# A change to a kernel

A Trainium2 kernel in raw Bass. Each change is traced through the code before it is run; then its result is given, and at the end why.

## The inputs

From the reference program:

~~~python
D_MODEL = 1024
BATCH = 1
SEQ = 256
DEPTH = 2
N_A = DEPTH // 2
N_B = DEPTH - N_A
D_FF = 2816
D_RNN = 1280
N_GATE_BLOCKS = 5
GATE_BW = D_RNN // N_GATE_BLOCKS
CONV_WIDTH = 4
LRU_C = 8.0
N_HEADS = 16
HEAD_DIM = D_MODEL // N_HEADS
DILATION_PAIRS = ((128, 1), (512, 4), (2048, 16))
N_GROUPS = len(DILATION_PAIRS)
DEEPNORM_ALPHA = float((2 * DEPTH) ** 0.25)
DEEPNORM_BETA = float((8 * DEPTH) ** -0.25)
LN_EPS = 1e-5
NEG_INF = -1e30
N_META = 16
CHUNK = 128
PAD = (-N_META) % CHUNK
RET_HEADS = 4
RET_DK = 48
RET_DV = 96
RET_QK = RET_HEADS * RET_DK
RET_W = RET_HEADS * RET_DV
POOL_WINDOWS = (2, 4, 8, 16)
POOL_GROUP = 64
POOL_W = len(POOL_WINDOWS) * POOL_GROUP
FOX_HEADS = 6
FOX_DH = 64
FOX_W = FOX_HEADS * FOX_DH
D_MIX = RET_W + POOL_W + FOX_W
IN_SPLITS = (RET_QK, RET_QK, RET_W, RET_W, POOL_W, FOX_W, FOX_W, FOX_W, FOX_HEADS)
D_IN = sum(IN_SPLITS)
D_FF_2 = -(-8 * D_MODEL // (3 * 256)) * 256
ROPE_BASE = 10000.0
NEG_INF_2 = -1e30
def setup_inputs(seed=0):
    out = dict(first_inputs(seed))
    for name, value in second_inputs(seed + 1).items():
        if name != "x":
            out[name + "_2"] = value
    return out
def setup_inputs(seed=0):
    import zlib
    import numpy as np
    out = dict(_drawn_inputs(seed))
    spreads = {}
    factors = {'rg_conv_b': 5.294,
     'rg_gate_b': 8.0,
     'ln_emb_g_2': 5.212,
     'ln_emb_b_2': 5.05,
     'ret_gn_g_2': 8.0,
     'ln1_g_2': 3.87,
     'ln1_b_2': 3.765,
     'ln2_g_2': 4.111,
     'ln2_b_2': 3.903}
    for name, (base, spread) in spreads.items():
        noise = np.random.default_rng([zlib.crc32(name.encode()), seed]).standard_normal(out[name].shape)
        drawn = base * np.exp(spread * noise) if base else spread * noise
        out[name] = __import__('jax').numpy.asarray(drawn.astype(out[name].dtype))
    for name, factor in factors.items():
        out[name] = (out[name] * factor).astype(out[name].dtype)
    return out
~~~

## The kernel

This version passes the check below. Parts that the changes do not touch are left out, as marked.

~~~python
import numpy as np
import concourse.bass as bass
from concourse import mybir
P = 128
D = 1024
KD = D // P
SEQ = 256
META = 16
TOK = SEQ + META
FF = 2816
KF = FF // P
HALF_F = KF // 2
# ... lines 13 to 29 left out
TOKEN_TILES = (slice(0, P), slice(P, SCORES))
# ... lines 31 to 110 left out
def build(nc, x_in, meta_in, par_in, con_in, bias_in, con2_in, poolw_in, weights, out):
# ... lines 112 to 121 left out
    def place(name, free, dtype=fp32):
        t = nc.alloc_sbuf_tensor_at(name, [P, *free], dtype, offset=cursor[0])
        cursor[0] += -(-4 * int(np.prod(free)) // 32) * 32
# ... lines 125 to 141 left out
    ident, ones_d, of_head = con[:, 0:P], con[:, P:2 * P], con[:, 2 * P:3 * P]
# ... lines 143 to 145 left out
    sums = place("sums", [2, TOK])
# ... lines 147 to 153 left out
    prod = place("prod", [2, TOK])
# ... lines 155 to 218 left out
    rot = place("rot", [4, TOK])
    assert cursor[0] <= hlo_at + KF * TOK * 4
    cursor[0] = rot_at
    sqh = place("sqh", [RET_TILES, TOK])
    cursor[0] = rot_in_at
    vr_tok = place("vr_tok", [3, RET_HEADS * RET_DV])
    assert cursor[0] <= rot_at
    psum = nc.psum_tensor("psum", [P, 8, 512], fp32)
    ps = psum.__enter__()
    sems = []
    def sem(name):
        s = nc.semaphore(name)
        sems.append(s)
        return s.__enter__()
    x_landed = [sem(f"x_landed{i}") for i in range(2)]
    par_landed = sem("par_landed")
    inputs_in = sem("inputs_in")
    zeros = sem("zeros")
    bias_landed = sem("bias_landed")
    con2_landed = sem("con2_landed")
    raw_landed = [sem(f"raw_landed{i}") for i in range(SLOTS)]
    w_hi_done = sem("w_hi_done")
    w_lo_done = sem("w_lo_done")
    chunk_used = sem("chunk_used")
    acc_free = sem("acc_free")
    x_hi_done = sem("x_hi_done")
    x_ready = sem("x_ready")
    ax_done = sem("ax_done")
    gate_done = sem("gate_done")
    small_out = sem("small_out")
    gate_whole = sem("gate_whole")
    up_whole = sem("up_whole")
    prod_done = sem("prod_done")
    half_added = sem("half_added")
    h_hi_done = sem("h_hi_done")
    h_ready = sem("h_ready")
    mean_done = sem("mean_done")
    shift_done = sem("shift_done")
# ... lines 257 to 262 stand in the diff
    value_means = sem("value_means")
    stat_done = sem("stat_done")
    msq_done = sem("msq_done")
    sq_done = sem("sq_done")
    var_ready = sem("var_ready")
    std_done = sem("std_done")
    rstd_done = sem("rstd_done")
    spread = sem("spread")
    xn_done = sem("xn_done")
    y_done = sem("y_done")
    out_landed = sem("out_landed")
    dve_step = sem("dve_step")
    act_step = sem("act_step")
    ser_e = sem("ser_e")
    spc_done = sem("spc_done")
    u_raw = sem("u_raw")
    pad_zero = sem("pad_zero")
    conv_done = sem("conv_done")
    u_hi_done = sem("u_hi_done")
    u_ready = sem("u_ready")
    tanh_done = sem("tanh_done")
    iu_done = sem("iu_done")
    dec_done = sem("dec_done")
    a2_done = sem("a2_done")
    v_arg = sem("v_arg")
    v_root = sem("v_root")
    gelu_done = sem("gelu_done")
    rg_prod = sem("rg_prod")
    rg_hi = sem("rg_hi")
    rg_ready = sem("rg_ready")
    vT_done = sem("vT_done")
    v_copied = sem("v_copied")
    round_scored = sem("round_scored")
    round_biased = sem("round_biased")
    scored = sem("scored")
    biased = sem("biased")
    nmax_done = sem("nmax_done")
    probs = sem("probs")
# ... lines 301 to 344 left out
            full = start
        for s in range(SLOTS * full, count):
            body(s // SLOTS, s % SLOTS)
    def at(st, i, j):
        return SLOTS * i + (st.n0 + j), (st.n0 + j) % SLOTS, i + (st.n0 + j) // SLOTS
    def ahead(st, i, j):
        cols = st.cols
        if isinstance(i, int) and SLOTS * i + j + AHEAD >= st.chunks:
            if st.next is None:
                return None
            cols = st.next.cols
        return *at(st, i, j + AHEAD), cols
    def early_split(st, i, j):
        return (st.name == "o" or st.name.startswith("mixo")) and isinstance(i, int) and SLOTS * i + j < 2
    norms = [("out0", SEQ, "x"), ("rg_out", SEQ, "x"), ("out1", SEQ, "x"), ("out2", SEQ, "x"),
             ("o", SEQ, "x"), ("out3", SEQ, "y"), ("emb", TOK, "x"), ("mixo0", TOK, "x"),
             ("out4", TOK, "x"), ("mixo1", SEQ, "x"), ("out5", SEQ, "y")]
    norm_no = {name: n for n, (name, _, _) in enumerate(norms)}
    version, versions = {"start": 0}, 1
    for name, _, kind in norms:
        if kind == "x":
            version[name] = versions
            versions += 1
    tok0 = lambda T: TOK - T
    x_of = {}
    now = "start"
    for st in stages:
        x_of[st.name] = version[now]
        if st.name in norm_no:
            now = st.name if st.name in version else "emb"
    tokens = {st.name: SEQ if st.n0 < by_name["mix0"].n0 or st.n0 > by_name["mix1"].n0 else TOK for st in stages}
    h_at = lambda st: META if st.name == "mixo1" else 0
    token_starts = lambda T: [tok0(T) + min(t * P, T - P) for t in range(-(-T // P))]
    two_banks = lambda s: s % 2
    round_bank = lambda n, e: 2 + 2 * (n % 2) + e
    mix_evicted = lambda st, kind, n: st.u0 + MIX_SLOT[kind, n] + 1
    decayed = lambda h: s_fox[:, h, 0:KEYS_ALL] if h < 2 else pT_fox[:, h - 2, :]
# ... lines 382 to 387 stand in the diff
    acc = lambda bank, T: ps[:, bank, 0:T]
    two_parts = lambda st: st.name[:-1] in ("in", "out") and tokens[st.name] == SEQ
    part = lambda bank, n: ps[:, bank, SEQ * n:SEQ * (n + 1)]
    halves_added = {f: sum(KD - 1 for g in range(f) if tokens[f"out{g}"] == SEQ) for f in range(6)}
    pairs_apart = {f: sum(KF for g in range(f) if tokens[f"in{g}"] == SEQ) for f in range(6)}
    h_base = [KF * f for f in range(6)]
    @block.sync
    def _(sp):
        def load(st, i, j, first=False):
            n, slot, _ = at(st, i, j)
            if not first:
                sp.wait_ge(w_lo_done, n - SLOTS + 1)
            sp.dma_start(raw[slot][:, 0:st.cols], weights[st.name][SLOTS * i + j]).then_inc(raw_landed[slot], 16)
        for st in stages:
            start = 0
            if st.n0 == 0:
                for j in range(SLOTS):
                    load(st, 0, j, first=True)
                    if j < 2:
                        half = slice(KD // 2 * j, KD // 2 * (j + 1))
                        sp.dma_start(r[:, half, META:TOK], x_in[:, half, :]).then_inc(x_landed[j], 16)
                    if j == 1:
                        sp.dma_start(par[:, :], par_in).then_inc(par_landed, 16)
                sp.dma_start(con[:, :], con_in).then_inc(inputs_in, 16)
                sp.dma_start(r[:, :, 0:META], meta_in).then_inc(inputs_in, 16)
                start = 1
            if st.name == "in1":
                sp.wait_ge(rg_ready, len(H_PARTS))
                sp.dma_start(dist[:, :, :], bias_in).then_inc(bias_landed, 16)
            if st.name == "in3":
                sp.wait_ge(at_ready, PAIRS)
                for j in range(SLOTS):
                    load(st, 0, j)
                    part = slice(N_B * j // SLOTS, N_B * (j + 1) // SLOTS)
                    sp.dma_start(con2[:, part], con2_in[:, part]).then_inc(con2_landed, 16)
                sp.dma_start(poolw[:, :, :, ], poolw_in).then_inc(con2_landed, 16)
                start = 1
            full = st.chunks // SLOTS
# ... lines 426 to 438 left out
    def _(pe):
        def products(slot, tile, hi, lo, bank, T, start, stop, rows=P):
            w = slice(tile * P, (tile + 1) * P)
            nc.tensor.matmul(acc(bank, T), whi[slot][0:rows, w], hi, start=start, stop=False)
            nc.tensor.matmul(acc(bank, T), whi[slot][0:rows, w], lo, start=False, stop=False)
            return nc.tensor.matmul(acc(bank, T), wlo[slot][0:rows, w], hi, start=False, stop=stop)
        def wide_products(slot, tile, split, bank, start, stop):
            w = slice(tile * P, (tile + 1) * P)
            nc.tensor.matmul(ps[:, bank, :], whi[slot][:, w], split, start=start, stop=False)
            return nc.tensor.matmul(part(bank, 0), wlo[slot][:, w], split[:, 0], start=False, stop=stop)
        def x_tile(k, T):
            return x_hi[:, k, tok0(T):TOK], x_lo[:, k, tok0(T):TOK]
        def x_products(st, slot, k, bank):
            T = tokens[st.name]
            if two_parts(st):
                return wide_products(slot, k, x_split[:, :, k, tok0(T):TOK], bank, k == 0, k == KD - 1)
# ... lines 455 to 494 left out
        def h_products(st, i, j, k, start, stop):
            T = tokens[st.name]
            t = slice(h_at(st), h_at(st) + T)
# ... lines 498 to 503 left out
        def keep_warm(count):
            for _ in range(count):
                nc.tensor.matmul(acc(7, SEQ), h_hi[:, 0, 0:P], h_hi[:, 0, 0:SEQ], start=True, stop=True)
        def shift(st, i, j):
            if isinstance(i, int) and i == 0 and j == (2 if st.chunks == 2 * KD else 1):
                T = tokens[st.name]
                pe.wait_ge(inputs_in, 32)
                pe.wait_ge(acc_free, st.u0 + 1)
                nc.tensor.matmul(acc(7, T), ones_d, r[:, 0, tok0(T):TOK], start=True, stop=True).then_inc(shift_done, 1)
        def ffn(f):
# ... lines 514 to 516 left out
            T = tokens[so.name]
# ... lines 518 to 524 left out
                    if t == 0 or k >= KF - 2:
                        pe.wait_ge(h_ready, h_base[f] + (HALF_F if k == 0 else KF - 2 if t == 0 else k + 1))
                    if two_parts(so) and not (isinstance(i, int) and 4 * i + j >= so.chunks - 2):
                        last = wide_products(slot, t, h_split[:, :, k, 0:T], j // 2, k == 0, k == KF - 1)
                    else:
                        last = products(slot, t, h_hi[:, k, 0:T], h_lo[:, k, 0:T], j // 2, T, k == 0, k == KF - 1)
                last.then_inc(chunk_used, 1)
                shift(so, i, j)
            steps(pe, so.chunks, half, start=1)
        def layer_norm(name):
            n = norm_no[name]
            T = norms[n][1]
            t = slice(tok0(T), TOK)
            starts = token_starts(T)
            def means(tile, first=False, last=False):
                return nc.tensor.matmul(acc(mean_bank(name), T), ones_d, tile[:, t], start=first, stop=last)
            def token_means(tile, bank, first=True, last=True):
                for m, c in enumerate(starts):
                    ins = nc.tensor.matmul(ps[:, bank, m:m + 1], tile[:, c:c + P], ones_d[:, 0:1],
                                           start=first and m == 0, stop=last and m == len(starts) - 1, skip_group_check=True)
                return ins
            if name == "emb":
                for k in range(KD):
                    pe.wait_ge(y_done, k + 1)
                    ins = means(r[:, k, :], k == 0, k == KD - 1)
                ins.then_inc(mean_done, 1)
                for k in range(EMB_SQUARES):
                    pe.wait_ge(sq_done, KD * n + k + 1)
                    token_means(sq[:, k, :], 5, k == 0, False)
                pe.wait_ge(emb_squares, 1)
                ins = token_means(sums[:, 1, :], 5, False)
            else:
                ns = norm_stages.index(name)
                pe.wait_ge(ax_shifted, (KD - 1) * (ns + 1))
                keep_warm(7)
                pe.wait_ge(values_summed, ns + 1)
                means(sums[:, 0, :], True, True).then_inc(mean_done, 1)
                token_means(sums[:, 0, :], 2).then_inc(value_means, 1)
# ... lines 563 to 575 stand in the diff
            first_chunks(st)
            dense = [s for s, (kind, _) in enumerate(RG_ORDER) if kind != "gate"]
            for s in range(FIRST, st.chunks):
                kind, b = RG_ORDER[s]
                i, j = s // SLOTS, s % SLOTS
                if kind != "gate":
                    c = dense.index(s)
                    from_x(st, i, j, c % 4, st.u0 + (dense[c - 4] + 1 if c >= 4 else 0))
                    continue
                n, slot, _ = at(st, i, j)
                pe.wait_ge(w_lo_done, n + 1)
                if b:
                    pe.wait_ge(acc_free, st.u0 + RG_ORDER.index(("gate", b - 1)) + 1)
                pe.wait_ge(u_ready, 2 * b + 2)
                for m in range(4):
                    for k in range(2):
                        c = KR + 2 * b + k
                        last = products(slot, 2 * m + k, h_hi[:, c, 0:SEQ], h_lo[:, c, 0:SEQ], 4 + m, SEQ, k == 0, k == 1)
                last.then_inc(chunk_used, 1)
            early = range(H_PARTS[0][0], H_PARTS[1][1])
            for n in range(2):
                pe.wait_ge(rg_ready, n + 1)
                for j in range(2):
                    for k in range(*H_PARTS[n]):
                        begin(so, j, k)
            def ready(k):
                for n, (first, _) in enumerate(H_PARTS):
                    if k == first:
                        pe.wait_ge(rg_ready, n + 1)
            steps(pe, so.chunks, lambda i, j: from_h(so, i, j, KR, ready=ready, begun=(early, early, (), ())))
        def keys_values():
            st = by_name["kv"]
            all_from_x(st, lambda i, j: SLOTS * i + (st.u0 + j - 3))
            pe.wait_ge(acc_free, st.u0 + st.units)
            for t in range(2):
                for m in range(KD):
                    last = nc.tensor.transpose(ps[:, 4 + 2 * t + m // 4, (m % 4) * P:(m % 4 + 1) * P],
                                               sq[:, m, t * P:(t + 1) * P], ident)
            last.then_inc(vT_done, 1)
        def attention():
# ... lines 616 to 623 left out
            def scores(n):
# ... lines 625 to 628 left out
                for queries, keys in ((slice(0, P), slice(0, P)), (slice(P, SEQ), slice(0, SEQ))):
                    for e in range(2):
                        rows = slice(HD * e, HD * (e + 1))
# ... lines 632 to 686 left out
        def hybrid(l):
# ... lines 688 to 696 left out
            def token_tiles(t):
                return slice(QT_AT[t], QT_AT[t] + QT[t])
            def fox_scores(pair):
# ... lines 700 to 714 left out
                for q in range(3):
                    for h in heads:
                        rows = slice(HD * (h % 2), HD * (h % 2 + 1))
                        nc.tensor.matmul(out(h, q), qf[rows, pair, token_tiles(q)], kf[rows, pair, 0:FOX_COLS[q]],
                                         start=q != 1, stop=False, skip_group_check=True)
                for q in range(3):
                    for h in heads:
                        rows = slice(HD * (h % 2), HD * (h % 2 + 1))
# ... lines 723 to 758 left out
            def ret_scores():
                pe.wait_ge(rot_done, 4 * (l + 1))
                for k in range(3):
                    for half in range(2):
                        for h in range(RET_HEADS):
                            rows = slice(32 * h, 32 * h + 32)
# ... lines 765 to 782 left out
            def ret_variance():
                pe.wait_ge(ret_sq, RET_TILES * (l + 1))
                for n, (t, h) in enumerate(RET_SHARES):
                    c = RET_HEADS * t + h
                    ins = nc.tensor.matmul(ps[32 * h:32 * h + 32, 5, 0:TOK], of_head[:, c:c + 1].broadcast_to([P, 32]), sqh[:, t, :],
                                           start=n < RET_HEADS, stop=h in (0, 3) or n >= RET_HEADS, skip_group_check=True)
                ins.then_inc(ret_var, 1)
            def ret_spread(t):
# ... lines 791 to 793 left out
                nc.tensor.matmul(acc(5, TOK), con2[:, B_EXP + P * t:B_EXP + P * (t + 1)], std4[:, :],
                                 start=True, stop=True).then_inc(ret_bc, 1)
            def pool_products():
                pe.wait_ge(pool_done, l + 1)
                pe.wait_ge(biased, f0 + FOX_HEADS)
                for m in range(2):
                    last = nc.tensor.matmul(acc(2 + m, TOK), poolw[:, l, m, :], w_b[:, m, POOL_PAD:], start=True, stop=True)
# ... lines 801 to 849 left out
                    pe.wait_ge(at_ready, PAIRS + 3 * l + k - (RET_TILES + 2) + 1)
            for n, k in enumerate(BEGIN_ORDER):
                if n == 2:
                    fox_values(2)
                ready(k)
                for j in range(2):
                    begin(so, j, k, BEGIN_ORDER[0])
            early = BEGIN_ORDER
            steps(pe, so.chunks, lambda i, j: from_h(so, i, j, MIX_K, ready=ready, begun=(early, early, (), ())))
        pe.wait_ge(zeros, 1)
        for _ in range(8):
            nc.tensor.matmul(acc(7, SEQ), sums[:, 0, 0:P], sums[:, 0, 0:SEQ], start=True, stop=True)
        ffn(0)
        layer_norm("out0")
        recurrent()
        layer_norm("rg_out")
        ffn(1)
        layer_norm("out1")
        keys_values()
        ffn(2)
        layer_norm("out2")
        attention()
        layer_norm("o")
        ffn(3)
        layer_norm("out3")
        layer_norm("emb")
        for l in range(LAYERS_2):
            hybrid(l)
            layer_norm(f"mixo{l}")
            ffn(4 + l)
            layer_norm(f"out{4 + l}")
    @block.gpsimd
    def _(pool):
        for name in norm_stages:
            if by_name[name].next:
                n, slot, _, cols = ahead(by_name[name].next, 0, 0)
                pool.wait_ge(w_lo_done, n)
# ... lines 887 to 892 stand in the diff
        def link(ins):
            own[0] += 1
            ins.then_inc(act_step, 1)
            act.wait_ge(act_step, own[0])
        def round_chunk(n, slot, rnd, cols, count=1):
            act.wait_ge(raw_landed[slot], 16 * rnd + 16)
            if not isinstance(n, int) or n >= SLOTS:
                act.wait_ge(chunk_used, n - SLOTS + 1)
            nc.scalar.activation(whi[slot][:, 0:cols], raw[slot][:, 0:cols], ACT.Copy).then_inc(w_hi_done, count)
        def next_chunk(st, i, j, count=1):
            a = ahead(st, i, j)
            if a:
                round_chunk(*a, count)
        def round_ahead(st, i, j, count=1):
            if early_split(st, i, j):
                return
            if st.name in behind_norm and isinstance(i, int) and i == 0:
                if j < 2:
                    next_chunk(st, i, j + 2)
                if not st.name.startswith("mix"):
                    residual((0, 0, 2, 5)[j], (0, 2, 5, KD)[j])
            else:
                next_chunk(st, i, j, count)
        last_norm = []
        def residual(first, end):
            n, t = last_norm
            for k in range(first, end):
                nc.scalar.activation(ax[:, k, t], r[:, k, t], ACT.Identity, scale=ALPHA,
                                     bias=ab[:, KD * n + k:KD * n + k + 1]).then_inc(ax_done, 1)
        def root_table():
            nc.scalar.activation(spare[:, :], eps[:, :], ACT.Sqrt)
        def before_norm(st):
            if st.next:
                round_chunk(*ahead(st.next, 0, 0))
        def start():
            round_chunk(0, 0, 0, stages[0].cols)
            for k in range(KD):
                act.wait_ge(x_landed[k // (KD // 2)], 16)
                nc.scalar.activation(x_hi[:, k, META:TOK], r[:, k, META:TOK], ACT.Copy).then_inc(x_hi_done, 1)
# ... lines 932 to 934 left out
            nc.scalar.activation(ab[:, :], par[:, C_B:C_B + N_LN * KD], ACT.Copy, scale=ALPHA)
            link(nc.scalar.activation(lser[:, 0, :], par[:, C_LAM:C_LAM + KR], ACT.Abs))
            nc.scalar.activation(lser[:, 1, :], lser[:, 0, :], ACT.Exp, scale=-1.0).then_inc(ser_e, 1)
        def first_ax(half):
            for k in range(KD // 2 * half, KD // 2 * (half + 1)):
                nc.scalar.activation(ax[:, k, META:TOK], r[:, k, META:TOK], ACT.Copy, scale=ALPHA).then_inc(ax_done, 1)
        def ffn(f):
            st = by_name[f"in{f}"]
            T = tokens[st.name]
            def round_product(i, b):
                act.wait_ge(prod_done, 2 * i + (pairs_apart[f] + b + 1))
                nc.scalar.activation(h_hi[:, 2 * i + b, 0:T], prod[:, b % 2, 0:T], ACT.Copy).then_inc(h_hi_done, 1)
            def step(i, j):
# ... lines 948 to 950 left out
                if two_parts(st):
# ... lines 952 to 955 left out
                    nc.scalar.activation(small[:, b, j % 2, :], part(j, 1), ACT.Copy).then_inc(small_out, 1)
# ... lines 957 to 959 left out
                elif j % 2 == 0:
                    act.wait_ge(chunk_used, SLOTS * i + (st.n0 + j + 1))
                    act.wait_ge(acc_free, 2 * i + (st.u0 + j // 2 - 1))
                    nc.scalar.activation(sgate[:, j // 2, 0:T], acc(j, T), ACT.Silu).then_inc(gate_done, 1)
            steps(act, st.chunks, step, start=1)
            if two_parts(st):
                round_product(st.chunks // SLOTS, -1)
            so = by_name[f"out{f}"]
            def out_step(i, j):
                round_ahead(so, i, j)
                if isinstance(i, int) and SLOTS * i + j == so.chunks - SLOTS:
                    root_table()
                if j % 2:
                    if isinstance(i, int) and SLOTS * i + j == so.chunks - 1:
                        before_norm(so)
                    square(so, 2 * i, j // 2)
            steps(act, so.chunks, out_step, start=1)
        def square(st, i, j):
            T = tokens[st.name]
            t = slice(tok0(T), TOK)
            if isinstance(i, int) and i + j == 0:
                return
            if isinstance(i, int) and i + j == 1:
                act.wait_ge(shifted, norm_stages.index(st.name) + 1)
                nc.scalar.activation(sq[:, 0, t], r[:, 0, t], ACT.Square).then_inc(sq_done, 1)
            act.wait_ge(acc_free, i + (st.u0 + j + 1))
            nc.scalar.activation(sq[:, i + j, t], r[:, i + j, t], ACT.Square).then_inc(sq_done, 1)
        def squares(st):
            def step(i, j):
                m = SLOTS * i + j
                round_ahead(st, i, j)
                if m == SLOTS:
                    root_table()
                if m:
                    square(st, 0, m - 1)
                if m == st.chunks - 1:
                    before_norm(st)
            steps(act, st.chunks, step)
            square(st, 0, st.chunks - 1)
        def layer_norm(name):
            n = norm_no[name]
            _, T, kind = norms[n]
            t = slice(tok0(T), TOK)
# ... lines 1003 to 1009 stand in the diff
                nc.scalar.activation(std_t[:, 0:nt], ps[:, 5, 0:nt], ACT.Sqrt, bias=eps[:, 0:1]).then_inc(std_done, 1)
            else:
                ns = norm_stages.index(name)
                act.wait_ge(value_means, ns + 1)
# ... lines 1014 to 1019 stand in the diff
            b = lambda k: par[:, C_B + KD * n + k:C_B + KD * n + k + 1]
            for k in range(KD):
                act.wait_ge(xn_done, KD * n + k + 1)
                if kind == "x":
                    nc.scalar.activation(x_hi[:, k, t], r[:, k, t], ACT.Identity, bias=b(k)).then_inc(x_hi_done, 1)
                else:
                    nc.scalar.activation(r[:, k, t], r[:, k, t], ACT.Identity, bias=b(k)).then_inc(y_done, 1)
            last_norm[:] = n, t
        def recurrent():
            st = by_name["rg"]
            col = lambda c, k: par[:, c + k:c + k + 1]
            def round_u(m):
                act.wait_ge(conv_done, m + 1)
                nc.scalar.activation(h_hi[:, KR + m, 0:SEQ], uc[:, m, :], ACT.Copy).then_inc(u_hi_done, 1)
            def tanh(m):
                nc.scalar.activation(tnh[:, m, :], dec[:, m, :], ACT.Tanh, scale=spc[:, m:m + 1]).then_inc(tanh_done, 1)
            def decay(m):
                act.wait_ge(tanh_done, m + 1)
                nc.scalar.activation(dec[:, m, :], dec[:, m, :], ACT.Exp, scale=nspc[:, m:m + 1]).then_inc(dec_done, 1)
            def decay_squared(half):
                act.wait_ge(dec_done, 5 * half + 5)
                if half:
                    act.wait_ge(v_arg, 1)
                nc.scalar.activation(a2[:, :, :], dec[:, 5 * half:5 * half + 5, :], ACT.Square).then_inc(a2_done, 1)
            def root(half):
                c = slice(5 * half, 5 * half + 5)
                act.wait_ge(v_arg, half + 1)
                nc.scalar.activation(tnh[:, c, :], tnh[:, c, :], ACT.Sqrt).then_inc(v_root, 1)
            def gelu(part):
                first, end = H_PARTS[part]
                act.wait_ge(acc_free, st.u0 + RG_ORDER.index(("y", end - 1)) + 1)
                nc.scalar.activation(ybr[:, first:end, :], ybr[:, first:end, :], ACT.Gelu_apprx_tanh).then_inc(gelu_done, 1)
            def round_result(part):
                first, end = H_PARTS[part]
                act.wait_ge(rg_prod, part + 1)
                nc.scalar.activation(h_hi[:, first:end, 0:SEQ], dec[:, first:end, :], ACT.Copy).then_inc(rg_hi, 1)
            act.wait_ge(pad_zero, 1)
            for s, (kind, m) in enumerate(RG_ORDER):
# ... lines 1058 to 1081 left out
                if kind == "u":
                    bank = acc((m % 4), SEQ)
                    if m >= 2:
                        act.wait_ge(conv_done, m - 1)
                    nc.scalar.activation(upad[:, m % 2, CONV - 1:], bank, ACT.Copy).then_inc(u_raw, 1)
                    nc.scalar.activation(uc[:, m, :], bank, ACT.Identity, scale=col(C_CW, (CONV - 1) * KR + m),
                                         bias=col(C_CB, m)).then_inc(acc_free, 1)
                elif kind == "gate":
                    for d in range(2):
                        nc.scalar.activation(dec[:, 2 * m + d, :], acc(4 + d, SEQ), ACT.Sigmoid, bias=col(C_GB, 2 * m + d))
                    for d in range(2):
                        last = nc.scalar.activation(ybr[:, 2 * m + d, :], acc(6 + d, SEQ), ACT.Sigmoid,
                                                    bias=col(C_GB, KR + 2 * m + d))
                    last.then_inc(acc_free, 1)
                else:
                    act.wait_ge(iu_done, m // 2 + 1)
                    nc.scalar.activation(ybr[:, m, :], acc((KR + m) % 4, SEQ), ACT.Copy).then_inc(acc_free, 1)
# ... lines 1099 to 1102 left out
        def keys_values():
            st = by_name["kv"]
            for s in range(2 * KD):
# ... lines 1106 to 1108 left out
                nc.scalar.activation(dst, acc(s % SLOTS, SEQ), ACT.Copy).then_inc(acc_free, 1)
            act.wait_ge(vT_done, 1)
            for t in range(2):
                for half in range(2):
                    nc.scalar.activation(v_tok[:, t, 512 * half:512 * half + 512], ps[:, 4 + 2 * t + half, :],
                                         ACT.Copy).then_inc(v_copied, 1)
        def attention():
            st = by_name["q"]
            def query_tile(s):
# ... lines 1118 to 1121 left out
                nc.scalar.activation(qT[:, hp % 2, g, :], acc(two_banks(s), SEQ), ACT.Copy,
# ... lines 1123 to 1132 left out
            def copy_transposed(a):
# ... lines 1134 to 1137 left out
                nc.scalar.activation(pT[:, e, :], ps[:, 6, 0:SCORES], ACT.Copy).then_inc(pT_copied, 1)
            def round_output(hp):
                act.wait_ge(pv_done, 2 * hp + 2)
                nc.scalar.activation(h_hi[:, hp, 0:SEQ], acc(7, SEQ), ACT.Copy).then_inc(at_hi, 1)
# ... lines 1142 to 1159 left out
        def hybrid(l):
# ... lines 1161 to 1163 left out
            def tile(s):
                src = acc(mix_bank(s), TOK)
# ... lines 1166 to 1184 left out
                nc.scalar.activation(dst, src, ACT.Copy, scale=scale).then_inc(acc_free, 1)
# ... lines 1186 to 1200 left out
            def copy_transposed(h):
# ... lines 1202 to 1204 left out
                for k in range(3):
                    c = slice(KEY_AT[k], KEY_AT[k] + KEY_COLS[k])
                    last = nc.scalar.activation(pT_fox[0:QT[k], h % 2, c], ps[0:QT[k], 4, c], ACT.Copy)
                last.then_inc(pT_copied, 1)
            def round_output(hp):
                act.wait_ge(pv_done, HEADS + f0 + 2 * hp + 2)
                nc.scalar.activation(h_hi[:, RET_TILES + 2 + hp, :], acc(5, TOK), ACT.Copy).then_inc(at_hi, 1)
            def copy_values():
                cols = FOX_W
                act.wait_ge(vt2_done, 2 * l + 2)
                for t in range(3):
                    last = nc.scalar.activation(vf_tok[0:QT[t], t, 0:cols], ps[0:QT[t], 2 + t, 0:cols], ACT.Copy)
                last.then_inc(vt2_copied, 1)
            def copy_output(t):
                act.wait_ge(ret_o, RET_TILES * l + t + 1)
                nc.scalar.activation(osb[:, t, :], acc(RET_BANK[t], TOK), ACT.Copy).then_inc(ret_osb, 1)
                nc.scalar.activation(sqh[:, t, :], acc(RET_BANK[t], TOK), ACT.Square).then_inc(ret_sq, 1)
            for s in range(WIN_TILES):
# ... lines 1223 to 1227 left out
                if s == 3:
                    nc.scalar.activation(sel_r[:, :], con2[:, B_SEL:B_SEL + FOX_HEADS * P], ACT.Copy).then_inc(sel_done, 1)
# ... lines 1230 to 1234 left out
                if s == 12:
                    act.wait_ge(ret_var, l + 1)
                    nc.scalar.activation(std4[:, :], acc(5, TOK), ACT.Sqrt, bias=eps[:, 0:1]).then_inc(ret_std, 1)
# ... lines 1238 to 1265 left out
            for m in range(2):
                nc.scalar.activation(h_hi[:, RET_TILES + m, :], acc(2 + m, TOK), ACT.Copy,
# ... lines 1268 to 1286 left out
        layer_norm("emb")
# ... lines 1288 to 1293 left out
    def _(dve):
# ... lines 1295 to 1301 left out
        def rest_of_chunk(n, slot, rnd, cols):
            dve.wait_ge(w_hi_done, n + 1)
            V.tensor_tensor(wlo[slot][:, 0:cols], raw[slot][:, 0:cols], f(whi[slot][:, 0:cols]),
                            ALU.subtract).then_inc(w_lo_done, 1)
# ... lines 1306 to 1326 left out
        def start():
            V.memset(sums[:, :, :], 0.0).then_inc(zeros, 1)
# ... lines 1329 to 1331 left out
            for k in range(KD):
                dve.wait_ge(x_hi_done, k + 1)
                V.tensor_tensor(x_lo[:, k, META:TOK], r[:, k, META:TOK], f(x_hi[:, k, META:TOK]),
                                ALU.subtract).then_inc(x_ready, 1)
# ... lines 1336 to 1348 left out
        def ffn(fn):
            st = by_name[f"in{fn}"]
            T = tokens[st.name]
            h0 = h_base[fn]
            def rest_of_product(i, b):
                dve.wait_ge(h_hi_done, 2 * i + (h0 + b + 1))
                V.tensor_tensor(h_lo[:, 2 * i + b, 0:T], prod[:, b % 2, 0:T], f(h_hi[:, 2 * i + b, 0:T]),
                                ALU.subtract).then_inc(h_ready, 1)
            def step(i, j):
# ... lines 1358 to 1360 left out
                if two_parts(st):
# ... lines 1362 to 1372 left out
                    V.tensor_tensor(prod[:, b, 0:T], sgate[:, b, 0:T], whole[:, b, 1, :], ALU.mult).then_inc(prod_done, 1)
                elif j % 2:
# ... lines 1375 to 1378 left out
                    V.tensor_tensor(prod[:, b, 0:T], sgate[:, b, 0:T], acc(j, T), ALU.mult).then_inc(acc_free, 1)
                    dve.wait_ge(acc_free, 2 * i + (st.u0 + b + 1))
                    V.tensor_copy(h_hi[:, p, 0:T], prod[:, b, 0:T]).then_inc(h_hi_done, 1)
                    dve.wait_ge(h_hi_done, 2 * i + (h0 + b + 1))
                    V.tensor_tensor(h_lo[:, p, 0:T], prod[:, b, 0:T], f(h_hi[:, p, 0:T]),
                                    ALU.subtract).then_inc(h_ready, 1)
# ... lines 1385 to 1393 left out
        def add_tile(st, i, j, bank, chunks_used, scale):
            T = tokens[st.name]
            t = slice(tok0(T), TOK)
# ... lines 1397 to 1399 left out
            def less_shift(tile, signal):
                return V.scalar_tensor_tensor(tile, acc(7, T), float(-KD), tile, ALU.mult, ALU.add).then_inc(signal, 1)
            if first:
                dve.wait_ge(ax_done, KD * (x_of[st.name] + 1))
            if isinstance(i, int) and m == 1:
                dve.wait_ge(shift_done, norm_stages.index(st.name) + 1)
                less_shift(r[:, 0, t], shifted)
            if not first:
                less_shift(ax[:, m, t], ax_shifted)
                dve.wait_ge(ax_shifted, i + ((KD - 1) * norm_stages.index(st.name) + j))
            if not first and not (isinstance(i, int) and m == 1):
                dve.wait_ge(sq_done, i + (KD * norm_no[st.name] + j))
                V.tensor_tensor(sums[:, :, t], sums[:, :, t], r_sq[:, :, i + (j - 1), t], ALU.add)
# ... lines 1413 to 1417 left out
            V.scalar_tensor_tensor(r[:, m, t], acc(bank, T), scale, ax[:, m, t], ALU.mult, ALU.add).then_inc(acc_free, 1)
            if isinstance(i, int) and m == 1:
                dve.wait_ge(sq_done, KD * norm_no[st.name] + 1)
                V.tensor_copy(sums[:, :, t], r_sq[:, :, 0, t])
            if last:
                dve.wait_ge(acc_free, st.u0 + st.units)
                V.tensor_tensor(sums[:, 0, t], sums[:, 0, t], r[:, m, t], ALU.add).then_inc(values_summed, 1)
                dve.wait_ge(sq_done, KD * (norm_no[st.name] + 1))
                V.tensor_tensor(sums[:, 1, t], sums[:, 1, t], sq[:, m, t], ALU.add).then_inc(squares_summed, 1)
        def add_to_ax(st):
            def step(i, j):
                rest_ahead(st, i, j)
                add_tile(st, SLOTS * i, j, j, SLOTS * i + (st.n0 + j + 1), 1.0)
            steps(dve, st.chunks, step)
        def layer_norm(name):
            n = norm_no[name]
            _, T, kind = norms[n]
            t = slice(tok0(T), TOK)
            nt = len(token_starts(T))
            def centre(k):
                mean = acc(mean_bank(name), T).unsqueeze(1).broadcast_to([P, 2, T])
                V.tensor_tensor(r[:, k:k + 2, t], r[:, k:k + 2, t], mean, ALU.subtract).then_inc(xc_done, 1)
            dve.wait_ge(mean_done, n + 1)
            if name == "emb":
                for k in range(0, KD, 2):
                    centre(k)
                for k in range(EMB_SQUARES + 1, KD):
                    dve.wait_ge(sq_done, KD * n + k + 1)
                    part = sq[:, EMB_SQUARES, :] if k == EMB_SQUARES + 1 else sums[:, 1, :]
                    link(V.tensor_tensor(sums[:, 1, :], part, sq[:, k, :], ALU.add))
                dve.sem_inc(emb_squares, 1)
            else:
                centre(0)
                ns = norm_stages.index(name)
                dve.wait_ge(msq_done, ns + 1)
                dve.wait_ge(stat_done, n + 1)
                V.tensor_tensor(var_t[:, 0:nt], ps[:, 5, 0:nt], msq[:, 0:nt], ALU.subtract).then_inc(var_ready, 1)
            dve.wait_ge(std_done, n + 1)
# ... lines 1456 to 1470 stand in the diff
                if k and kind == "x":
                    c = C_B + KD * n + k - 1
                    dve.wait_ge(x_hi_done, KD * v + k)
                    V.scalar_tensor_tensor(x_lo[:, k - 1, t], r[:, k - 1, t], par[:, c:c + 1], f(x_hi[:, k - 1, t]),
                                           ALU.add, ALU.subtract).then_inc(x_ready, 1)
            if name != "out3":
                nxt = by_name["out3" if name == "emb" else name].next
                if nxt:
                    dve.wait_ge(w_lo_done, nxt.n0 + 3)
                    rest_of_chunk(*ahead(nxt, 0, 1))
        def recurrent():
            st = by_name["rg"]
            V.memset(upad[:, :, 0:CONV - 1], 0.0).then_inc(pad_zero, 1)
            def rest_of_u(m):
                dve.wait_ge(u_hi_done, m + 1)
                V.tensor_tensor(h_lo[:, KR + m, 0:SEQ], uc[:, m, :], f(h_hi[:, KR + m, 0:SEQ]), ALU.subtract).then_inc(u_ready, 1)
            def convolve(m):
                dve.wait_ge(u_raw, m + 1)
                dve.wait_ge(acc_free, st.u0 + RG_ORDER.index(("u", m)) + 1)
                for j in range(CONV - 1):
                    ins = V.scalar_tensor_tensor(uc[:, m, :], upad[:, m % 2, j:j + SEQ],
                                                 par[:, C_CW + j * KR + m:C_CW + j * KR + m + 1], uc[:, m, :], ALU.mult, ALU.add)
                    if j < CONV - 2:
                        link(ins)
                ins.then_inc(conv_done, 1)
            def gate_input(b):
                dve.wait_ge(acc_free, st.u0 + RG_ORDER.index(("gate", b)) + 1)
                c = slice(2 * b, 2 * b + 2)
                V.tensor_tensor(uc[:, c, :], uc[:, c, :], ybr[:, c, :], ALU.mult).then_inc(iu_done, 1)
            def root_argument(half):
                c = slice(5 * half, 5 * half + 5)
                dve.wait_ge(a2_done, half + 1)
                V.scalar_tensor_tensor(tnh[:, c, :], a2[:, :, :], 1.0, tnh[:, c, :], ALU.add, ALU.mult).then_inc(v_arg, 1)
            def scaled_input(part):
                c = slice(*H_PARTS[part])
                dve.wait_ge(v_root, min(part, 1) + 1)
                V.tensor_tensor(uc[:, c, :], uc[:, c, :], tnh[:, c, :], ALU.mult).then_inc(dve_step, 1)
# ... lines 1508 to 1515 left out
            def product(part):
                c = slice(*H_PARTS[part])
# ... lines 1518 to 1520 left out
            def rest_of_result(part):
                first, end = H_PARTS[part]
                dve.wait_ge(rg_hi, part + 1)
                V.tensor_tensor(h_lo[:, first:end, 0:SEQ], dec[:, first:end, :], f(h_hi[:, first:end, 0:SEQ]),
                                ALU.subtract).then_inc(rg_ready, 1)
            for s, (kind, m) in enumerate(RG_ORDER):
                if (kind, m) in RG_VECTOR:
# ... lines 1528 to 1531 left out
                    V.tensor_tensor(wlo[slot][:, 0:cols], raw[slot][:, 0:cols], f(whi[slot][:, 0:cols]),
                                    ALU.subtract).then_inc(w_lo_done, 1)
# ... lines 1534 to 1564 left out
        def attention():
# ... lines 1566 to 1593 left out
            def rest_of_output(hp):
                dve.wait_ge(at_hi, hp + 1)
                V.tensor_tensor(h_lo[:, hp, 0:SEQ], acc(7, SEQ), f(h_hi[:, hp, 0:SEQ]), ALU.subtract).then_inc(at_ready, 1)
# ... lines 1597 to 1611 left out
        def hybrid(l):
# ... lines 1613 to 1618 left out
            def cumulative_logits(part):
                e, s, s2, p = sgate[lr, 1, :], prod[lr, 0, :], prod[lr, 1, :], frow[lr, 0, :]
# ... lines 1621 to 1660 left out
            def rest_of_output(hp):
                dve.wait_ge(at_hi, PAIRS + 3 * l + hp + 1)
                k = RET_TILES + 2 + hp
                V.tensor_tensor(h_lo[:, k, :], acc(5, TOK), f(h_hi[:, k, :]), ALU.subtract).then_inc(at_ready, 1)
            def rotate(which):
# ... lines 1666 to 1668 left out
                for half, (p, q, op) in enumerate(((cos, sin, ALU.subtract), (sin, cos, ALU.add))):
# ... lines 1670 to 1674 left out
            def pool(part):
                dve.wait_ge(acc_free, mix_evicted(st, "pool", 1))
                end = POOL_PAD + TOK
                both = slice(0, 2)
                tok = slice(POOL_PAD, end)
                if part == 1:
                    cnt = con2[:, B_CNT:B_CNT + 2 * TOK].rearrange("p (m t) -> p m t", m=2)
                    link(V.tensor_tensor(w_b[:, :, tok], w_b[:, :, tok], cnt, ALU.mult))
                    V.tensor_tensor(w_b[:, :, tok], w_b[:, :, tok], up[:, :, tok], ALU.subtract).then_inc(pool_done, 1)
# ... lines 1684 to 1693 left out
            def decay(h):
# ... lines 1695 to 1697 left out
                for k in range(3):
                    at = slice(KEY_AT[k], KEY_AT[k] + KEY_COLS[k])
# ... lines 1700 to 1702 left out
            def centre_values():
# ... lines 1704 to 1708 left out
                for t in range(3):
                    n = QT[t]
                    less = v_sum[0:n, t, :].unsqueeze(2).broadcast_to([n, RET_HEADS, RET_DV])
# ... lines 1712 to 1714 left out
            def norm_output(t):
                n = RET_TILES * l + t
                dve.wait_ge(ret_bc, n + 1)
                V.scalar_tensor_tensor(osb[:, t, :], osb[:, t, :], par[:, C_GN + n:C_GN + n + 1], acc(5, TOK),
                                       ALU.mult, ALU.mult).then_inc(ret_norm, 1)
            def gated(t):
# ... lines 1721 to 1726 left out
                V.tensor_tensor(h_lo[:, t, :], osb[:, t, :], f(h_hi[:, t, :]), ALU.subtract).then_inc(ret_ready, 1)
            def rest_of_pool(m):
                dve.wait_ge(pool_hi, 2 * l + m + 1)
                V.scalar_tensor_tensor(h_lo[:, RET_TILES + m, :], acc(2 + m, TOK),
                                       par[:, C_PS + 2 * l + m:C_PS + 2 * l + m + 1], f(h_hi[:, RET_TILES + m, :]),
                                       ALU.mult, ALU.subtract).then_inc(pool_ready, 1)
# ... lines 1733 to 1813 left out
        layer_norm("emb")
# ... lines 1815 to 1824 left out
def constants():
# ... lines 1826 to 1867 left out
    for n, w in enumerate(POOL_WINDOWS):
        rows = slice(64 * (n % 2), 64 * (n % 2) + 64)
# ... lines 1870 to 1894 left out
def kernel(**inputs):
# ... lines 1896 to 1936 left out
    for l in range(LAYERS_2):
        for n in range(len(POOL_WINDOWS)):
            s = slice(64 * (n % 2), 64 * (n % 2) + 64)
# ... lines 1940 to 1954 left out
~~~

## The check

Each version is built for the chip and then run in the instruction-level simulator with its race detector on. The run must end, and the outputs must be finite and agree with the reference within bounds. A version can fail by a data race, a semaphore race, a deadlock, NaN or inf, wrong values, a read of memory that it has not written, or a refusal by the build. The simulator fills memory that was never written with NaN and refuses most reads of bytes that still belong to an earlier tile.

## Change 1, to the kernel above

~~~diff
--- before.py
+++ after.py
@@ -257,6 +257,9 @@
     shifted = sem("shifted")
     ax_shifted = sem("ax_shifted")
     xc_done = sem("xc_done")
+    mean_again = sem("mean_again")
+    mean_copied = sem("mean_copied")
+    pool_centred = sem("pool_centred")
     emb_squares = sem("emb_squares")
     values_summed = sem("values_summed")
     squares_summed = sem("squares_summed")
@@ -382,6 +385,7 @@
     out_bank = (4, 5, 6, 7)
     mix_bank = lambda s: s if s < 4 else s % 2
     logits, carry = slice(0, HD), slice(HD, 2 * HD)
+    xc_before = lambda n: 2 * n + (2 if n > norm_no["emb"] else 0)
     mean_bank = lambda name: 3 if name == "emb" else 4
     norm_stages = [x[0] for x in norms if x[0] != "emb"]
     behind_norm = {a.next.name for a in stages if a.name in norm_no and a.next}
@@ -563,13 +567,19 @@
                 pe.wait_ge(squares_summed, ns + 1)
                 ins = token_means(sums[:, 1, :], 5)
             ins.then_inc(stat_done, 1)
-            keep_warm(6)
+            if name == "emb":
+                keep_warm(6)
+            else:
+                nc.tensor.matmul(acc(3, T), ones_d, sums[:, 0, t], start=True, stop=True).then_inc(mean_again, 1)
+                keep_warm(3)
             pe.wait_ge(rstd_done, n + 1)
             for m, c in enumerate(starts):
                 ins = nc.tensor.matmul(ps[:, 6, c - starts[0]:c - starts[0] + P], rstd_t[:, m:m + 1].broadcast_to([P, P]),
                                        ident, start=True, stop=True)
             ins.then_inc(spread, 1)
             keep_warm(12)
+            if name != "emb":
+                pe.wait_ge(mean_copied, norm_stages.index(name) + 1)
         def recurrent():
             st, so = by_name["rg"], by_name["rg_out"]
             pe.wait_ge(acc_free, st.u0)
@@ -887,6 +897,12 @@
                 pool.wait_ge(w_hi_done, n + 1)
                 nc.gpsimd.tensor_tensor(wlo[slot][:, 0:cols], raw[slot][:, 0:cols], whi[slot][:, 0:cols].bitcast(fp32),
                                         ALU.subtract).then_inc(w_lo_done, 1)
+            T = tokens[name]
+            t = slice(tok0(T), TOK)
+            pool.wait_ge(mean_copied, norm_stages.index(name) + 1)
+            for k in (4, 6):
+                mean = prod[:, 0, t].unsqueeze(1).broadcast_to([P, 2, T])
+                nc.gpsimd.tensor_tensor(r[:, k:k + 2, t], r[:, k:k + 2, t], mean, ALU.subtract).then_inc(pool_centred, 1)
     @block.scalar
     def _(act):
         own = [0]
@@ -1003,7 +1019,7 @@
             nt = len(token_starts(T))
             if name == "emb":
                 for k in range(KD):
-                    act.wait_ge(xc_done, 4 * n + k // 2 + 1)
+                    act.wait_ge(xc_done, xc_before(n) + k // 2 + 1)
                     nc.scalar.activation(sq[:, k, :], r[:, k, :], ACT.Square).then_inc(sq_done, 1)
             if name == "emb":
                 act.wait_ge(stat_done, n + 1)
@@ -1014,6 +1030,8 @@
                 nc.scalar.activation(msq[:, 0:nt], ps[:, 2, 0:nt], ACT.Square).then_inc(msq_done, 1)
                 act.wait_ge(var_ready, ns + 1)
                 nc.scalar.activation(std_t[:, 0:nt], var_t[:, 0:nt], ACT.Sqrt, bias=eps[:, 0:1]).then_inc(std_done, 1)
+                act.wait_ge(mean_again, ns + 1)
+                nc.scalar.activation(prod[:, 0, t], acc(3, T), ACT.Copy).then_inc(mean_copied, 1)
             nxt = None if name == "out3" else by_name["out3" if name == "emb" else name].next
             if nxt:
                 round_chunk(*ahead(nxt, 0, 1))
@@ -1456,15 +1474,12 @@
             V.reciprocal(rstd_t[:, 0:nt], std_t[:, 0:nt]).then_inc(rstd_done, 1)
             if name != "emb":
                 centre(2)
-                centre(4)
             dve.wait_ge(spread, n + 1)
-            dve.wait_ge(xc_done, 4 * n + 3)
+            dve.wait_ge(xc_done, xc_before(n + 1))
             v = version.get(name, 0)
             for k in range(KD + 1):
-                if k == 2 and name != "emb":
-                    centre(6)
-                if k == 6:
-                    dve.wait_ge(xc_done, 4 * n + 4)
+                if k in (4, 6) and name != "emb":
+                    dve.wait_ge(pool_centred, 2 * norm_stages.index(name) + k // 2 - 1)
                 if k < KD:
                     V.scalar_tensor_tensor(r[:, k, t], r[:, k, t], par[:, C_G + KD * n + k:C_G + KD * n + k + 1],
                                            acc(6, T), ALU.mult, ALU.mult).then_inc(xn_done, 1)
~~~

### Trace

1. Hunks in order.
   - Semaphores `mean_again`, `mean_copied`, `pool_centred` are added.
   - `xc_before` gives the base count of `xc_done` for a norm.
   - PE `layer_norm`: outside "emb", six warm matmuls become one matmul of `sums[:, 0, t]` into bank 3 plus three warm ones. A wait on `mean_copied` is added at the end.
   - GpSimd: after its weight chunk it subtracts `prod[:, 0, t]` from `r` tiles 4-5 and 6-7.
   - ACT: the "emb" wait uses `xc_before`. Elsewhere ACT copies bank 3 into `prod[:, 0, t]`.
   - DVE: `centre(4)` and `centre(6)` go; the `xc_done` waits change; waits on `pool_centred` come at k = 4 and 6.

2. Counts of `xc_done`. `norms` puts "emb" at index 6. Each other norm now does `centre(0)` and `centre(2)`, which is 2 increments; "emb" does 4.
   - n = 0: `xc_before(1)` = 2.
   - n = 5 (out3): `xc_before(6)` = 12, which is 6 × 2.
   - n = 6 (emb): the ACT wait is 12 + k // 2 + 1, from 13 to 16. The DVE wait is `xc_before(7)` = 14 + 2 = 16, which is 12 + 4.
   - n = 7: `xc_before(8)` = 18, which is 16 + 2. n = 10: 24, which is 16 + 4 × 2.

   All are reached exactly. The removed `4 * n + 4` wait guarded tiles 6-7 in "emb"; 16 now covers all four pairs before the loop.

3. Counts of the new semaphores. `norm_stages` has ten names. For ns = 0 DVE waits `2 * ns + k // 2 - 1`: k = 4 gives 1, k = 6 gives 2. For ns = 5 (out3) the values are 11 and 12; for ns = 9 they are 19 and 20. GpSimd adds 2 per name, tiles 4-5 first, then 6-7, so value 2ns+1 means tiles 4-5 and 2ns+2 both. `mean_again` and `mean_copied` each rise by one per name and are awaited at ns + 1. Could another engine meet those waits? Each has a single incrementing engine in the printed lines, so no.

4. Shapes. GpSimd uses `tokens[name]`, the others `norms[n][1]`. Do they agree? out0, rg_out, out1, out2, o and out3 precede mix0, so 256. mixo0 and out4 lie between mix0 and mix1, so 272. mixo1 and out5 follow mix1, so 256. The table has the same values. `t` is 16:272 or 0:272. `prod` is `[P, 2, 272]`, so `prod[:, 0, t]` broadcast to `[P, 2, T]` matches `r[:, k:k + 2, t]`. The new lines sit outside `if by_name[name].next`, so out5 is served also.

5. Operand legality. GpSimd reads and writes only SBUF; the Trainium skill states that GpSimd cannot access PSUM, and copying the mean through ACT respects that. `prod` and `r` are fp32 in SBUF; `place` defaults to fp32. The ACT read of bank 3 is 4-byte PSUM to SBUF. The matmul is at most 272 fp32 columns, 1088 bytes, inside one 2 KiB bank, with `start=True`. The operands `ones_d` and `sums[:, 0, t]` are those of the existing `means(sums[:, 0, :], True, True)`.

6. Bank 3 before the new matmul. Could an output stage still have unread data there? The `o` stage hands bank `j`, 0 to 3, to `add_tile`. The last tile of DVE does `dve.wait_ge(acc_free, st.u0 + st.units)` before it increments `values_summed`, and PE waits on `values_summed` and on `squares_summed`. So every eviction is complete. ffn output stages use `j // 2`, banks 0 and 1; their input banks were drained before `h_ready`. Bank 3 is free.

7. Bank 3 after it. The next stage's products or "emb" (`mean_bank` 3) would overwrite it. PE now ends the norm with `pe.wait_ge(mean_copied, ...)`, and what stands before that on PE goes to bank 6 (`spread`) and bank 7 (`keep_warm`). The copy is therefore complete before any later PE write. DVE reads banks 4, 5 and 6 in the norm, so no third engine is in bank 3.

8. `prod` before the copy. Earlier users are the ffn products (written by DVE; read by ACT `round_product` and by DVE) and `cumulative_logits` on DVE. Is a DVE read possibly pending when ACT writes? ACT waits `mean_again`, which PE issues after `squares_summed`. For two-part stages the rounded products feed `h_ready`, which PE needs before the outputs whose evictions precede `squares_summed`. The logits belong to a hybrid whose outputs likewise precede its norm. The hidden placements between lines 155 and 218 are not printed; `prod` itself is a plain `place`.

9. `prod` after the copy. GpSimd reads it for both pairs. The next ffn writer is DVE, which at k = 6 waited for `2 * ns + 2`, both pairs done. The next ACT copy comes after a later DVE signal, hence after that too. Closed by `pool_centred`.

10. `r` tiles 4-7. Who last wrote them? `add_tile`, whose `acc_free` increments DVE itself awaits before `values_summed`. Who reads them? ACT `square`, and DVE when it adds them into `sums`; DVE waits `sq_done` at `KD * (norm_no + 1)` before it increments `squares_summed`. PE, then `mean_again`, then ACT, then `mean_copied`, then GpSimd: both the writes and the reads are complete before GpSimd's first access. GpSimd's two instructions touch disjoint tiles, and neither reads what the other wrote, so the skill's warning about unsynchronised Q7 cores does not bite.

11. `r` after GpSimd. DVE scales tile 4 only after 2ns+1 and tile 6 after 2ns+2; tiles 5 and 7 belong to the same instructions. Tiles 0 to 3 wait for `xc_before(n + 1)`. At k = 4 the `x_lo` of tile 3 is independent. ACT reads tile k after `xn_done`. No tile is scaled uncentred or centred twice: DVE 0-3, GpSimd 4-7.

12. `sums`. The new matmul reads plane 0 later than before. The next write is a DVE `tensor_copy` in a later stage, or in "emb" plane 1 only. DVE has then passed `pool_centred`, which follows `mean_copied` and `mean_again`. Ordered.

13. Cycle check for a norm. PE: `stat_done`, `mean_again`, then a wait on `rstd_done`. ACT: msq, std after `var_ready`, then `mean_again`. `std_done` does not depend on the new wait, so DVE reaches `reciprocal` and PE goes on to `spread`. ACT increments `mean_copied` before its next `round_chunk`. GpSimd first needs `w_lo_done` n and `w_hi_done` n + 1: `before_norm` supplies the high half in the stage before, and the low-half chunks ahead come from the stage steps. DVE waits for GpSimd at k = 4, having no duty GpSimd needs after that point. DVE's closing `w_lo_done` wait at `nxt.n0 + 3` rests on the chunk GpSimd does before the mean. PE's last wait needs only ACT. No cycle.

14. Removing `centre(6)` drops a bank 4 read; `centre(2)` is confirmed by `xc_done` before the x tiles appear, so bank 4 is released no later than before. The mean value is the same `ones_d` product of the same sums, so the numbers agree.

15. Nothing found fails. The riskiest new access is GpSimd's in-place write of `r` tiles beside DVE's scaling; `dve.wait_ge(pool_centred, 2 * norm_stages.index(name) + k // 2 - 1)` closes it, and `mean_copied` closes bank 3. What remains is the unprinted aliasing of `prod` and users of `xc_done` in left-out lines. The forecast is a pass.

Verdict before the run: it passes the check (chance of passing: 90 in 100).

### Result

The version passed the check. It also gave the right result on a Trainium2 chip.

## Why change 1 passed

A near version deadlocked:

~~~text
DeadlockException: Deadlock detected!
simulate(): machine quiescent with 20 timeline(s) still parked — deadlock:
  core 0 I-10146: parked on SemWait { wait: SyncWait { sync_type: semaphore, id: 131, ant_name: Some("mean_again"), wait_mode: sem_ge_imm, wait_value: Some(1), wait_reg: None }, receive_overhead_ns: 8 }
  core 0 I-13118: parked on SemWait { wait: SyncWait { sync_type: semaphore, id: 115, ant_name: Some("x_hi_done"), wait_mode: sem_ge_imm, wait_value: Some(9), wait_reg: None }, receive_overhead_ns: 7 }
[cut]
~~~

From that version to this one:

~~~diff
--- before.py
+++ after.py
@@ -568,5 +568,9 @@
                 ins = token_means(sums[:, 1, :], 5)
             ins.then_inc(stat_done, 1)
-            keep_warm(6)
+            if name == "emb":
+                keep_warm(6)
+            else:
+                nc.tensor.matmul(acc(3, T), ones_d, sums[:, 0, t], start=True, stop=True).then_inc(mean_again, 1)
+                keep_warm(3)
             pe.wait_ge(rstd_done, n + 1)
             for m, c in enumerate(starts):
~~~

The place most easily broken is the chain that brings the mean to GpSimd. ACT waits `act.wait_ge(mean_again, ns + 1)` before it copies bank 3 into `prod` and increments `mean_copied`. In the printed code only one instruction increments `mean_again`: the PE matmul `nc.tensor.matmul(acc(3, T), ones_d, sums[:, 0, t], start=True, stop=True).then_inc(mean_again, 1)`.

The near version has only `keep_warm(6)` there. Its message shows I-10146 parked on `mean_again` at 1, likely ACT in the first norm, "out0". The other parked wait, `x_hi_done` at 9, is likely DVE's `KD * v + k` with v = 1 and k = 1. The start gives 8 increments, and the ninth lies behind ACT's parked wait. The rule comes from the code and the message: a wait on a semaphore that nothing increments never ends.

The matmul's place also keeps bank 3 safe. It follows the `squares_summed` wait, after DVE has awaited `st.u0 + st.units`. PE later waits on `mean_copied` before it leaves the norm. That ordering satisfies the Trainium skill's rule that two engines must not access one bank and quadrant at once.

On the GpSimd side, `pool_centred` orders its centring before DVE scales tiles 4 to 7.

The trace in hindsight. Step 13 decided it, by following `mean_again` from PE through ACT to GpSimd and DVE; step 3 gives the counts. The recount agrees: "emb" awaits 13 to 16, `xc_before(11)` is 24, and `pool_centred` runs to 20 over ten norms.

Step 13's claim about `nxt.n0 + 3` rests on the unprinted value of `AHEAD`. Steps 8 and 15 leave open the placements and other users in left-out lines. The simulator pass settles those doubts for the simulated run, and the chip result shows right output there. Neither is a proof for every run on a chip.

To carry over. When a change makes one engine wait on a new semaphore so that another can take over work, find the instruction that increments it on every trip, and check that nothing this instruction waits for depends on work that lies behind the waiter's wait.
